# A change to a kernel

A Trainium2 kernel in raw Bass. Each change is traced through the code before it is run; then its result is given, and at the end why.

## The inputs

From the reference program:

~~~python
D_MODEL = 1024
BATCH = 1
SEQ = 1024
DEPTH = 1
RET_HEADS = 4
RET_HEAD_DIM = 128
RET_WIDTH = RET_HEADS * RET_HEAD_DIM
RET_CHUNK = 128
SWA_Q_HEADS = 8
SWA_KV_HEADS = 2
SWA_HEAD_DIM = 64
SWA_WIDTH = SWA_Q_HEADS * SWA_HEAD_DIM
SWA_KV_WIDTH = SWA_KV_HEADS * SWA_HEAD_DIM
WINDOW = 128
MIX_WIDTH = RET_WIDTH + SWA_WIDTH
IN_COLS = 4 * RET_WIDTH + SWA_WIDTH + 2 * SWA_KV_WIDTH
ROPE_THETA = 10000.0
PEER_HEADS = 8
PEER_N_KEYS = 128
PEER_N_EXPERTS = PEER_N_KEYS * PEER_N_KEYS
PEER_QUERY_DIM = 256
PEER_HALF = PEER_QUERY_DIM // 2
PEER_TOPK = 16
PEER_TOKEN_BLOCK = 128
LN_EPS = 1e-5
GN_EPS = 1e-6
ALPHA = (2.0 * DEPTH) ** 0.25
BETA = (8.0 * DEPTH) ** -0.25
NEG_INF = -1e30
kernel_name = "hymba_retnet_swa_peer_deepnorm"
_drawn_inputs = setup_inputs
def setup_inputs(seed: int = 0) -> dict:
    key = jax.random.key(seed)
    ks = jax.random.split(key, 13)
    f32 = jnp.float32
    col_scale = jnp.concatenate([
        jnp.ones((2 * RET_WIDTH,), f32),
        jnp.full((RET_WIDTH,), BETA, f32),
        jnp.ones((RET_WIDTH,), f32),
        jnp.ones((SWA_WIDTH + SWA_KV_WIDTH,), f32),
        jnp.full((SWA_KV_WIDTH,), BETA, f32),
    ])
    x = jax.random.normal(ks[0], (BATCH, SEQ, D_MODEL), f32)
    w_in = jax.random.normal(ks[1], (DEPTH, D_MODEL, IN_COLS), f32) * (D_MODEL ** -0.5) * col_scale
    ret_gn_w = 1.0 + 0.02 * jax.random.normal(ks[2], (DEPTH, RET_WIDTH), f32)
    swa_sinks = 0.5 * jax.random.normal(ks[3], (DEPTH, SWA_Q_HEADS), f32)
    w_out = jax.random.normal(ks[4], (DEPTH, MIX_WIDTH, D_MODEL), f32) * (MIX_WIDTH ** -0.5) * BETA
    ln1_w = 1.0 + 0.02 * jax.random.normal(ks[5], (DEPTH, D_MODEL), f32)
    ln1_b = 0.02 * jax.random.normal(ks[6], (DEPTH, D_MODEL), f32)
    w_pq = jax.random.normal(ks[7], (DEPTH, D_MODEL, PEER_HEADS * PEER_QUERY_DIM), f32) * (D_MODEL ** -0.5)
    peer_sub_keys = jax.random.normal(ks[8], (DEPTH, PEER_HEADS, 2, PEER_N_KEYS, PEER_HALF), f32) * (PEER_HALF ** -0.5)
    peer_u = jax.random.normal(ks[9], (DEPTH, PEER_N_EXPERTS, D_MODEL), f32) * (D_MODEL ** -0.5) * BETA
    peer_v = jax.random.normal(ks[10], (DEPTH, PEER_N_EXPERTS, D_MODEL), f32) * BETA
    ln2_w = 1.0 + 0.02 * jax.random.normal(ks[11], (DEPTH, D_MODEL), f32)
    ln2_b = 0.02 * jax.random.normal(ks[12], (DEPTH, D_MODEL), f32)
    return {"x": x, "w_in": w_in, "ret_gn_w": ret_gn_w, "swa_sinks": swa_sinks, "w_out": w_out,
            "ln1_w": ln1_w, "ln1_b": ln1_b, "w_pq": w_pq, "peer_sub_keys": peer_sub_keys,
            "peer_u": peer_u, "peer_v": peer_v, "ln2_w": ln2_w, "ln2_b": ln2_b}
def setup_inputs(seed=0):
    import zlib
    import numpy as np
    out = dict(_drawn_inputs(seed))
    spreads = {}
    factors = {'ret_gn_w': 5.7, 'swa_sinks': 8.0, 'ln2_w': 2.829, 'ln2_b': 2.887}
    for name, (base, spread) in spreads.items():
        noise = np.random.default_rng([zlib.crc32(name.encode()), seed]).standard_normal(out[name].shape)
        drawn = base * np.exp(spread * noise) if base else spread * noise
        out[name] = __import__('jax').numpy.asarray(drawn.astype(out[name].dtype))
    for name, factor in factors.items():
        out[name] = (out[name] * factor).astype(out[name].dtype)
    return out
~~~

## The kernel

This version passes the check below. Parts that the changes do not touch are left out, as marked.

~~~python
from contextlib import ExitStack
import itertools
import numpy as np
import concourse.bass as bass
from concourse import mybir
F32 = mybir.dt.float32
F32R = mybir.dt.float32r
U32 = mybir.dt.uint32
ACT = mybir.ActivationFunctionType
ALU = mybir.AluOpType
AX = mybir.AxisListType
P = 128
D = 1024
T = 1024
KT = D // P
TB = T // P
RH, RD = 4, 128
RW = RH * RD
QH, KVH, SD = 8, 2, 64
G = QH // KVH
SW, SKV = QH * SD, KVH * SD
COLS = 4 * RW + SW + 2 * SKV
ALPHA = 2.0 ** 0.25
LN_EPS, GN_EPS = 1e-5, 1e-6
PH, NK, TOPK = 8, 128, 16
PAIRS = 2 * PH
NEG = -1e30
LOWEST = -3.0e38
GROUP = 4
GT = 32
NG = NK // GROUP
GB = 2
XU = 64
DB = TB - GB
DT = DB * P
UB = 3
ZB = TB - UB
ZT = ZB * P
def bc(ap, axis, n):
    v = ap.unsqueeze(axis)
    shape = list(v.shape)
    shape[axis] = n
    return v.to_broadcast(shape)
def wait(eng, sem, value):
    if not isinstance(value, int) or value > 0:
        eng.wait_ge(sem, value)
def turns(eng, n, turn, last=1):
    turn(0)
    with eng.Fori(1, n - last) as i:
        turn(i)
    for i in range(n - last, n):
        turn(i)
class Chain:
    def __init__(self, eng, sem):
        self.eng, self.sem, self.n = eng, sem, 0
    def link(self, ins):
        self.n += 1
        ins.then_inc(self.sem, 1)
        self.eng.wait_ge(self.sem, self.n)
    def restart(self):
        self.eng.wait_ge(self.sem, self.n)
        self.eng.sem_clear(self.sem)
        self.n = 0
def memory(nc, ctx):
    def sb(name, shape, dt=F32):
        return ctx.enter_context(nc.sbuf_tensor(name, shape, dt))
    def bank(name):
        return ctx.enter_context(nc.psum_tensor(name, [P, 512], F32))
    def sem(name):
        return ctx.enter_context(nc.semaphore(name))
    return sb, bank, sem
def carve_late(room, *shapes):
    ends = list(itertools.accumulate([int(np.prod(shape)) for shape in shapes], initial=0))
    return [part(room.late[:, a:b], shape) for a, b, shape in zip(ends, ends[1:], shapes)]
def part(piece, shape):
    names = "abc"[:len(shape)]
    return piece.rearrange(f"p ({' '.join(names)}) -> p {' '.join(names)}", **dict(zip(names, shape)))
def project(nc, d, room):
    chunks = [("rot", 0, 512), ("rot", 512, 512), ("copy", 1024, 512), ("silu", 1536, 512),
              ("rot64", 2048, 512), ("kv", 2560, 256)]
    NB = 4
    OUT = 3
    WAVE = 3
    HALF = T // 2
    with ExitStack() as ctx:
        sb, bank, sem = memory(nc, ctx)
# ... lines 87 to 107 left out
        def finished(n):
            return (res_act, sum(by_act[:n + 1])) if by_act[n] else (res_dve, n + 1 - sum(by_act[:n + 1]))
# ... lines 110 to 171 left out
                def split_w(c, k):
                    w = chunks[c][2]
                    act.wait_ge(w_here[k], 16 * (c + 1))
                    if c >= 2:
                        act.wait_ge(tile_done, TB * (c - 1))
                    nc.scalar.activation(w_hi[:, c % 2, k, 0:w], w_raw[:, k, 0:w], ACT.Copy).then_inc(w_his, 1)
# ... lines 178 to 194 left out
            def _(pool):
                for c, (_, _, w) in enumerate(chunks):
                    for k in range(KT):
                        pool.wait_ge(w_his, c * KT + k + 1)
                        nc.gpsimd.tensor_tensor(w_lo[:, c % 2, k, 0:w], w_raw[:, k, 0:w],
                                                w_hi[:, c % 2, k, 0:w].bitcast(F32), ALU.subtract).then_inc(w_los, 1)
# ... lines 201 to 203 left out
                def rotate(src, out, cos, sin, heads, half):
                    n = heads * 2 * half
                    s4 = src.rearrange("p (h a f) -> p h a f", h=heads, a=2)
                    c4 = t_cos[:, 0:n].rearrange("p (h a f) -> p h a f", h=heads, a=2)
                    n4 = t_sin[:, 0:n].rearrange("p (h a f) -> p h a f", h=heads, a=2)
                    o4 = out.rearrange("p (h a f) -> p h a f", h=heads, a=2)
                    cosb = bc(bc(cos, 1, 2), 1, heads)
                    sinb = bc(bc(sin, 1, 2), 1, heads)
                    nc.vector.tensor_tensor(c4, s4, cosb, ALU.mult)
                    chain.link(nc.vector.tensor_tensor(n4, s4, sinb, ALU.mult))
                    chain.link(nc.vector.tensor_tensor(o4[:, :, 0], c4[:, :, 0], n4[:, :, 1], ALU.subtract))
                    return nc.vector.tensor_tensor(o4[:, :, 1], c4[:, :, 1], n4[:, :, 0], ALU.add)
# ... lines 216 to 244 left out
        sb, _, sem = memory(nc, ctx)
# ... lines 246 to 258 left out
        self.picked_g, self.z_rows = self.carve(UB, PH * TOPK), self.carve(UB, PH * TOPK)
# ... lines 260 to 278 left out
    def carve(self, *shape):
        n = int(np.prod(shape))
        piece = self.room[:, self.taken:self.taken + n]
        self.taken += n
        return part(piece, shape)
def attend(nc, d, hT_hi, hT_lo, room, spent):
    with ExitStack() as ctx:
        sb, bank, sem = memory(nc, ctx)
# ... lines 287 to 310 left out
        RQ, RK, SQ, SK = b[3], b[4], b[5], b[0]
        RS, Y, KV = b[4], b[5], b[4]
        PV, YT, MIX, HT = b[0], b[1:3], b[6:8], b[6:8]
# ... lines 314 to 332 left out
        def parts(i):
            return not (isinstance(i, int) and i == TB), not (isinstance(i, int) and i == 0)
        with nc.Block() as block:
# ... lines 336 to 339 left out
                def load_qk(i):
                    for c in (slice(0, 2 * RW), slice(4 * RW, COLS - SKV)):
                        sp.dma_start(pj[:, c], proj[i][:, c]).then_inc(qk_here, 16)
                def load_v(i):
                    for c in (slice(2 * RW, 4 * RW), slice(COLS - SKV, COLS)):
                        sp.dma_start(pj[:, c], proj[i][:, c]).then_inc(v_here, 16)
                def load_wo(k):
                    sp.dma_start(wo_raw[k % 4][:], d["w_out"][:, k]).then_inc(wo_here[k % 4], 16)
# ... lines 348 to 383 left out
                def project_out(i, a):
                    c = slice(a * 512, (a + 1) * 512)
                    for k in range(KT):
                        nc.tensor.matmul(MIX[a][:], yT_hi[:, k], wo_hi[:, k, c], start=(k == 0), stop=False)
                        nc.tensor.matmul(MIX[a][:], yT_hi[:, k], wo_lo[:, k, c], start=False, stop=False)
                        last = nc.tensor.matmul(MIX[a][:], yT_lo[:, k], wo_hi[:, k, c],
                                                start=False, stop=(k == KT - 1))
                    last.then_inc(mixed, 1)
# ... lines 392 to 477 left out
                def split_wo(ks):
                    for k in ks:
                        act.wait_ge(wo_here[k % 4], 16 * (k // 4 + 1))
                        nc.scalar.activation(wo_hi[:, k], wo_raw[k % 4][:], ACT.Copy).then_inc(wo_his, 1)
# ... lines 482 to 513 left out
            def _(pool):
                def split_wo(ks):
                    for k in ks:
                        pool.wait_ge(wo_his, k + 1)
                        nc.gpsimd.tensor_tensor(wo_lo[:, k], wo_raw[k % 4][:], wo_hi[:, k].bitcast(F32),
                                                ALU.subtract).then_inc(wo_los, 1)
                def turn(i):
# ... lines 521 to 537 left out
                    if back:
                        pool.wait_ge(lvar_here, i)
                        nc.gpsimd.tensor_tensor(l_rstd[:], l_var[:], minus_half[:, 0:1], ALU.pow).then_inc(lrstd_here, 1)
                    if front:
                        pool.wait_ge(var_here, i + 1)
                        nc.gpsimd.tensor_tensor(gn_rstd[:], gn_var[:], minus_half[:], ALU.pow).then_inc(rstd_here, 1)
                        if not back:
                            split_wo(range(4, KT))
                            pool.wait_ge(norm_here, 48)
                nc.gpsimd.memset(minus_half[:], -0.5).then_inc(own_pool, 1)
                pool.wait_ge(own_pool, 1)
                for past in spent:
                    pool.sem_clear(past)
                pool.wait_ge(const_here, 16 * 5)
                turns(pool, TB + 1, turn)
            @block.vector
            def _(v):
                chain = Chain(v, own)
                link = chain.link
                def turn(i):
                    front, back = parts(i)
                    if front:
                        wait(v, kept, i)
                        v.wait_ge(qkT, 4 * i + 2)
                        nc.vector.tensor_copy(rkT[:].rearrange("p h t -> p (h t)"), RK[:]).then_inc(q_evac_v, 1)
# ... lines 563 to 648 left out
class TopK:
    KEPT = [(0, 2, 16), (2, 2, 8), (4, 4, 4), (8, 8, 2)]
# ... lines 651 to 668 left out
    def top16(self, link, values, left, out, index):
        nc = self.nc
        link(nc.vector.max(out[:, 0:8], values))
        nc.vector.max_index(index[:, 0:8], out[:, 0:8], values)
        link(nc.vector.match_replace(left, out[:, 0:8], values, LOWEST))
        link(nc.vector.max(out[:, 8:16], left))
        link(nc.vector.max_index(index[:, 8:16], out[:, 8:16], left))
    def side(self, link, p, b, h, scores):
        self.top16(link, scores, self.s_left[:, p], self.top[:, p], self.top_i[:, b % 2, p, h])
# ... lines 678 to 691 left out
    def gaps(self, b):
        best = self.best[:, b % 2]
        return self.nc.vector.tensor_tensor(self.gap[:, b % 2], best, bc(best[:, :, 0], 2, TOPK), ALU.subtract)
# ... lines 695 to 711 left out
    def match(self, link, at):
        nc = self.nc
        rows = self.ab[:, :, at:at + 2].rearrange("p a h k -> p a (h k)")
        link(nc.vector.tensor_tensor(self.pick[:], bc(rows, 3, TOPK),
                                     bc(bc(self.places[:], 1, 2 * TOPK), 1, 2), ALU.is_equal))
# ... lines 717 to 731 left out
    def exp(self, b):
        return self.nc.scalar.activation(self.gap_e[:, b % 2], self.gap[:, b % 2], ACT.Exp)
    def gates(self, link, b):
        nc = self.nc
        link(nc.vector.tensor_reduce(self.gap_sum[:], self.gap_e[:, b % 2], AX.X, ALU.add))
        link(nc.vector.reciprocal(self.gap_r[:], self.gap_sum[:]))
        link(nc.vector.tensor_tensor(self.found[:, b % 2, 2], self.gap_e[:, b % 2], bc(self.gap_r[:], 2, TOPK), ALU.mult))
class ExpertTiles:
    def __init__(self, nc, ctx, room):
        sb, _, sem = memory(nc, ctx)
        self.ident, self.iota = room.ident, room.iota
        self.h_own = room.carve(D)
# ... lines 744 to 752 left out
    def hi(self, e):
        self.nc.scalar.activation(self.u_hi[e][:], self.u_raw[e][:], ACT.Copy).then_inc(self.u_hi_in[e], 1)
    def lo(self, e):
        self.nc.gpsimd.tensor_tensor(self.u_lo[e][:], self.u_raw[e][:], self.u_hi[e][:].bitcast(F32),
                                     ALU.subtract).then_inc(self.u_lo_in[e], 1)
def score(nc, d, hT_hi, hT_lo, tk, tiles, ahead):
    HT = T // 2
    with ExitStack() as ctx:
        sb, bank, sem = memory(nc, ctx)
# ... lines 762 to 776 left out
        with nc.Block() as block:
            @block.sync
            def _(sp):
                def load(h):
                    for p in range(2):
                        wait(sp, w_los, 2 * h - 1 + p)
                        sp.dma_start(w_raw[p], d["w_pq"][2 * h + p]).then_inc(w_here[p], 16)
                sp.dma_start(keysT[:], d["keysT"]).then_inc(keys_here, 16)
# ... lines 785 to 792 left out
            def _(pe):
                def query(h, p, a):
                    if a == 0:
                        pe.wait_ge(w_los, 2 * h + p + 1)
                    c = slice(a * HT, (a + 1) * HT)
                    for k in range(KT):
                        nc.tensor.matmul(q_ps[p][a][:], w_hi[p][:, k], hT_hi[:, k, c], start=(k == 0), stop=False)
                        nc.tensor.matmul(q_ps[p][a][:], w_hi[p][:, k], hT_lo[:, k, c], start=False, stop=False)
                        last = nc.tensor.matmul(q_ps[p][a][:], w_lo[p][:, k], hT_hi[:, k, c],
                                                start=False, stop=(k == KT - 1))
                    last.then_inc(q_done, 1)
                def scores(h, p):
                    for a in range(2):
                        pe.wait_ge(q_act, 4 * h + 2 * p + a + 1)
                        wait(pe, s_act, 4 * h)
                        for n in range(4):
                            tb = 4 * a + n
                            last = nc.tensor.matmul(s_ps[p][a][:, n * P:(n + 1) * P], qT[p][:, tb * P:(tb + 1) * P],
                                                    keysT[:, bass.ds(2 * h + p, 1), :].rearrange("p a k -> p (a k)"),
                                                    start=True, stop=True)
                        last.then_inc(s_done, 1)
                def turn(h):
                    query(h, 0, 0)
                    query(h, 0, 1)
                    query(h, 1, 0)
                    if isinstance(h, int) and h == 0:
                        pe.wait_ge(keys_here, 16)
                    scores(h, 0)
                    query(h, 1, 1)
                    scores(h, 1)
                turns(pe, PH, turn)
            @block.scalar
            def _(act):
                def split_w(h, p):
                    act.wait_ge(w_here[p], 16 * h + 16)
                    wait(act, q_done, 4 * h - 2 + 2 * p)
                    nc.scalar.activation(w_hi[p][:], w_raw[p], ACT.Copy).then_inc(w_his, 1)
                def query(h, p, a):
                    act.wait_ge(q_done, 4 * h + 2 * p + a + 1)
                    nc.scalar.activation(qT[p][:, a * HT:(a + 1) * HT], q_ps[p][a][:], ACT.Copy).then_inc(q_act, 1)
                def scores(h, p, a):
                    act.wait_ge(s_done, 4 * h + 2 * p + a + 1)
                    wait(act, s_stored, 16 * h)
                    wait(act, s_taken, h)
                    nc.scalar.activation(s_out[:, 4 * a:4 * a + 4, p], s_ps[p][a][:].rearrange("p (t k) -> p t k", k=NK),
                                         ACT.Copy).then_inc(s_act, 1)
                def turn(h):
                    last = isinstance(h, int) and h == PH - 1
# ... lines 841 to 861 left out
            @block.gpsimd
            def _(pool):
                pool.wait_ge(tiles.u_hi_in[0], 1)
                tiles.lo(0)
            @block.vector
# ... lines 867 to 869 left out
                def split_w(h, p):
                    v.wait_ge(w_his, 2 * h + p + 1)
                    nc.vector.tensor_tensor(w_lo[p][:], w_raw[p], w_hi[p][:].bitcast(F32),
                                            ALU.subtract).then_inc(w_los, 1)
                def search(h, b):
                    for p in range(2):
                        tk.side(link, p, b, h, tk.s_cp[:, b, p])
                    tk.pairs(link, b, h)
                    if h % 2:
                        tk.decode(link, b, h - 1, 2)
                        tk.match(link, 0)
                        tk.weigh(link, b, h // 2)
# ... lines 882 to 900 left out
def experts_in(nc, d, hT_hi, hT_lo, tk, tiles, ahead):
    CUT = ZT - 2 * P
    Q = PH // 2
    RING, EARLY = 6, 4
    PIECES = [(kind, h) for h in range(PH) for kind in (0, 1, "pairs")]
# ... lines 906 to 908 left out
    TOPK_SLOTS = 28
    DOTS = UB * PH * TOPK - XU
    SLOTS = 32
    PER_TURN = [34, 40, 34, 34, 34, 34, 62, 48]
    GATE_SLOTS = [SLOTS - 2] * (DB - 1) + [21]
    GATE_BLOCKS = list(range(UB, TB)) + list(range(GB, UB))
    DOT_BLOCKS = [0] + list(range(GB, UB)) + list(range(1, GB))
    FIRST = TB - DB
    PRODUCTS_AT = [28, 28, 29, 29, 30, 31][:ZB]
    with ExitStack() as ctx:
        sb, bank, sem = memory(nc, ctx)
# ... lines 920 to 926 left out
        rows_in = ahead.rows + ahead.v_raw
        rows_in = rows_in + [sb(f"u_rows{i}", [P, D]) for i in range(RING - len(rows_in))]
        h_own = tiles.h_own
        z_first, z_rest = [bank(f"z_first{e}") for e in range(2)], bank("z_rest")
        z_ps = [[z_first[e][:, 0:CUT], z_rest[:, e * 2 * P:(e + 1) * 2 * P]] for e in range(2)]
        h_ps = ctx.enter_context(nc.psum_tensor("h_ps", [P, D], F32))
        g_ps = [ctx.enter_context(nc.psum_tensor(f"g_ps{g}", [P, 4, NK], F32)) for g in range(2)]
        near = ctx.enter_context(nc.psum_tensor("near", [P, 512], F32))
# ... lines 935 to 943 left out
        hot_in = [sem(f"hot_in{g}") for g in range(2)]
        hot_g_in = [sem(f"hot_g_in{g}") for g in range(2)]
        g_done = [sem(f"g_done{g}") for g in range(2)]
        g_read = [sem(f"g_read{g}") for g in range(2)]
        g_stored = [sem(f"g_stored{b}") for b in range(2)]
        picked_in, h_here, h_taken = sem("picked_in"), sem("h_own_here"), sem("h_own_taken")
        late_gelu = sem("late_gelu")
        row_here = [sem(f"u_row_here{i}") for i in range(RING)]
        row_used = sem("u_row_used")
        own = sem("own_dve4")
        def own_rows(s, k):
            first, end = 8 if s == 0 else 0, 3 * SLOTS // 4 if s == TB - 1 else SLOTS
            n = end - first
            at = [sum(PER_TURN[:s]) + PER_TURN[s] * min(max(j - first, 0), n) // n for j in (k, k + 1)]
            return range(at[0], at[1])
        def pieces_at(k):
            n = len(PIECES)
            return PIECES[n * k // TOPK_SLOTS:n * (k + 1) // TOPK_SLOTS] if k < TOPK_SLOTS else []
        def steps_at(s, k):
            if s < FIRST or k < 1:
                return range(0)
            n, first = GATE_SLOTS[s - FIRST], SLOTS * (s - FIRST)
            k = min(k - 1, n)
            return range(first + SLOTS * k // n, first + SLOTS * min(k + 1, n) // n)
        def chunk(gm):
            return Q * (GATE_BLOCKS[gm // Q] - GB) + gm % Q
        LAST = GATE_BLOCKS[-1] - GB
        last_chunks = slice(Q * LAST, Q * LAST + Q)
        other_chunks = slice(0, Q * LAST) if LAST else slice(Q, Q * DB)
        with nc.Block() as block:
            @block.sync
            def _(sp):
                scores = d["scores"].rearrange("n h p k -> (n h) p k")
                gates = d["gates"].rearrange("c e i t -> e c (i t)")
                sp.wait_ge(ahead.h_out, 16 * TB)
                sp.dma_start(h_own[:], d["h"][DOT_BLOCKS[0]]).then_inc(h_here, 16)
                sp.wait_ge(ahead.s_stored, 16 * PH)
                moved = 1
                for m in range(Q * TB):
                    for j in range(2):
                        if m < Q * (TB - 2):
                            x = 2 * (m % 2) + j
                            wait(sp, s_taken[x], m // 2)
                            sp.dma_start(s_in[x][:], scores[2 * m + j + 2 * PH].rearrange(
                                "p (a k) -> p a k", a=2)).then_inc(s_here[x], 16)
                        for e in range(2):
                            if 2 * m + j:
                                sp.wait_ge(u_lo_in[e], 2 * m + j)
                                sp.dma_start(u_raw[e][:], d["uT"][4 * m + 2 * j + e]).then_inc(u_here[e], 16)
                    if moved < UB and own_rows(m // Q, m % Q * 8).start > PH * TOPK * (moved - 1):
                        sp.wait_ge(h_taken, moved)
                        sp.dma_start(h_own[:], d["h"][DOT_BLOCKS[moved]]).then_inc(h_here, 16)
                        moved += 1
                    n = m - Q * (TB - 1)
                    if n == 0:
                        sp.wait_ge(found_in, TB - 2)
                        sp.wait_ge(h_taken, UB)
                        for e in range(2):
                            sp.wait_ge(z_stored[e], 16 * 2)
                        sp.dma_start(ahead.z_in[:], d["z"].rearrange("n e t -> e n t")[:, 0:GROUP]).then_inc(ahead.z_here, 16)
                    elif n == 1:
                        for b in range(2):
                            sp.wait_ge(g_stored[b], 16 * Q * (DB - 1) // 2)
                        sp.dma_start(ahead.g_in[:, other_chunks], gates[:, other_chunks, 0:GROUP * GT]
                                     ).then_inc(ahead.g_here, 16)
                    elif n == 3:
                        sp.wait_ge(row_used, DOTS)
                        for e in range(2):
                            sp.dma_start(ahead.v_raw[e][:], d["v"][e]).then_inc(ahead.v_here[e], 16)
                        for b in range(2):
                            sp.wait_ge(g_stored[b], 16 * Q * DB // 2)
                        sp.dma_start(ahead.g_in[:, last_chunks], gates[:, last_chunks, 0:GROUP * GT]
                                     ).then_inc(ahead.g_here, 16)
                        for e in range(2):
                            sp.wait_ge(z_stored[e], 16 * 4)
                        sp.dma_start(ahead.g_in1[:], gates[:, :, GROUP * GT:2 * GROUP * GT]).then_inc(ahead.z1_here, 16)
# ... lines 1020 to 1024 left out
            def _(pe):
                pe.wait_ge(const_here, 16)
                def z_half(tile, a):
                    e, i = tile % 2, tile // 2
                    if a == 0:
                        pe.wait_ge(u_lo_in[e], i + 1)
                        wait(pe, z_read[e], 2 * i)
                    else:
                        wait(pe, z_read[1 - e], 2 * ((tile + 1) // 2))
                    cols = slice(UB * P, UB * P + CUT) if a == 0 else slice(UB * P + CUT, T)
                    o = z_ps[e][a]
# ... lines 1036 to 1040 left out
                def gates(step):
                    g = step % 2
                    pe.wait_ge(hot_g_in[g], step // 2 + 1)
                    wait(pe, g_read[g], step // 2)
                    for t in range(4):
                        last = nc.tensor.matmul(g_ps[g][:, t], hot[g][:, 1, t], hot1_g[g][:, t], start=True, stop=True)
                    last.then_inc(g_done[g], 1)
                for s in range(TB):
                    for k in range(SLOTS):
# ... lines 1050 to 1052 left out
                        if k == 0 and s >= FIRST:
                            b = GATE_BLOCKS[s - FIRST]
                            pe.wait_ge(found_in, b - 1 if b >= UB else TB - 1)
                            wait(pe, g_read[0], SLOTS // 2 * (s - FIRST))
                            for n in range(3):
                                src = tk.found[:, b % 2, n].rearrange("p h k -> p (h k)") if b >= UB else kept[:, n]
# ... lines 1059 to 1061 left out
            def _(act):
                def split_u(tile):
                    e, i = tile % 2, tile // 2
                    act.wait_ge(u_here[e], 16 * (i + 1))
                    wait(act, z_done[e], 2 * i)
                    tiles.hi(e)
                def scale_hot(step):
                    g, t0 = step % 2, 4 * (step % SLOTS)
                    act.wait_ge(hot_in[g], step // 2 + 1)
                    for t in range(4):
                        last = nc.scalar.activation(hot1_g[g][:, t], hot[g][:, 0, t], ACT.Copy,
                                                    scale=gT[:, t0 + t:t0 + t + 1])
                    last.then_inc(hot_g_in[g], 1)
                def take_gates(step):
                    g, gm, n = step % 2, step // 8, step % 8
                    b = gm % 2
                    act.wait_ge(g_done[g], step // 2 + 1)
                    if n == 0:
                        wait(act, g_stored[b], 16 * (gm // 2))
                    nc.scalar.activation(g_sb[b][:, :, 4 * n:4 * n + 4].rearrange("p i t -> p t i"), g_ps[g][:],
                                         ACT.Copy).then_inc(g_read[g], 1)
                    if n == 7:
                        act.wait_ge(g_read[0], 4 * gm + 4)
                        act.wait_ge(g_read[1], 4 * gm + 4)
                        act.dma_start(d["gates"][chunk(gm)], g_sb[b][:]).then_inc(g_stored[b], 16)
                for s in range(TB):
                    for k in range(SLOTS):
                        tile, a = s * SLOTS // 2 + k // 2, k % 2
                        e, i = tile % 2, tile // 2
                        if a == 0 and tile < NK - 1:
                            split_u(tile + 1)
                        act.wait_ge(z_done[e], 2 * i + a + 1)
                        if a == 0:
                            wait(act, z_stored[e], 16 * i)
                        c = slice(0, CUT) if a == 0 else slice(CUT, ZT)
                        nc.scalar.activation(z_sb[e][:, c], z_ps[e][a], ACT.Gelu).then_inc(z_read[e], 1)
# ... lines 1098 to 1101 left out
                            act.wait_ge(gaps, 1)
                            tk.exp(0).then_inc(exps, 1)
                        if s < TB - 2 and k == TOPK_SLOTS - 1:
                            act.wait_ge(gaps, s + 3 if s else 2)
                            tk.exp(s + 2).then_inc(exps, 1)
                        if s == 0 and k == SLOTS - 1:
                            act.wait_ge(gaps, 3)
                            tk.exp(1).then_inc(exps, 1)
                        if UB > GB and s == TB - 2 and k == SLOTS - 6:
                            act.wait_ge(row_used, 2 * PH * TOPK)
                            nc.scalar.activation(kept[:, 2], ahead.z_rows[:, GB], ACT.Gelu).then_inc(late_gelu, 1)
                        for step in steps_at(s, k):
                            scale_hot(step)
                        for step in steps_at(s, k - 1):
                            take_gates(step)
                for e in range(2):
                    act.wait_ge(z_stored[e], 16 * NK // 2)
                    act.wait_ge(g_stored[e], 16 * Q * DB // 2)
            @block.gpsimd
            def _(pool):
                def split_u(tile):
                    e, i = tile % 2, tile // 2
                    pool.wait_ge(u_hi_in[e], i + 1)
                    tiles.lo(e)
                def gather(i):
                    b, slot, r = DOT_BLOCKS[i // (PH * TOPK)], i % (PH * TOPK), i % RING
                    if slot == 0:
                        pool.wait_ge(picked_in, i // (PH * TOPK) + 1)
                    wait(pool, row_used, i - RING + 1)
                    nc.gpsimd.indirect_dma_start(
                        out=rows_in[r][:], out_offset=None, in_=d["u"],
                        in_offset=bass.IndirectOffsetOnAxis(ap=ahead.picked[:, b, slot:slot + 1], axis=0)
                    ).then_inc(row_here[r], 16)
                for s in range(TB):
                    for k in range(SLOTS):
                        tile = s * SLOTS // 2 + k // 2
                        if k % 2 == 0 and tile < NK - 1:
                            split_u(tile + 1)
                        if s == 0 and k == 4:
                            pool.wait_ge(ahead.s_stored, 16 * PH)
                        if s == 0 and 4 <= k < 4 + EARLY:
                            gather(k - 4)
                        for i in own_rows(s, k):
                            if i + EARLY < DOTS:
                                gather(i + EARLY)
            @block.vector
            def _(v):
                chain = Chain(v, own)
# ... lines 1150 to 1153 left out
                def keep_picked(b):
                    found = tk.found[:, b % 2].rearrange("p a h k -> p a (h k)")
                    nc.vector.tensor_copy(ahead.picked_g[:, b], found[:, 2])
                    if b >= GB:
                        nc.vector.tensor_copy(kept[:, 0:2], found[:, 0:2])
                    link(nc.vector.scalar_tensor_tensor(ahead.picked[:, b], found[:, 0], float(NK), found[:, 1],
                                                        ALU.mult, ALU.add))
                    nc.vector.engine_nop().then_inc(picked_in, 1)
# ... lines 1162 to 1179 left out
                            nc.vector.engine_nop().then_inc(s_taken[x], 1)
                def make_hot(step):
                    g, t0 = step % 2, 4 * (step % SLOTS)
                    wait(v, g_done[g], step // 2)
                    nc.vector.tensor_tensor(hot[g][:], bc(bc(iota_ps, 1, 4), 1, 2), bc(iT[:, :, t0:t0 + 4], 3, NK),
                                            ALU.is_equal).then_inc(hot_in[g], 1)
                def dot(i):
                    b, slot, r = DOT_BLOCKS[i // (PH * TOPK)], i % (PH * TOPK), i % RING
                    v.wait_ge(row_here[r], 16 * (i // RING + 1))
                    wait(v, row_used, i)
                    if slot == 0:
                        v.wait_ge(h_here, 16 * (i // (PH * TOPK) + 1))
                        link(nc.vector.tensor_copy(h_ps[:], h_own[:]))
                        nc.vector.engine_nop().then_inc(h_taken, 1)
                    nc.vector.tensor_tensor_reduce(rows_in[r][:], rows_in[r][:], h_ps[:], 1.0, 0.0, ALU.mult, ALU.add,
                                                   ahead.z_rows[:, b, slot:slot + 1]).then_inc(row_used, 1)
                def first_product(t):
                    c = slice(t * P, (t + 1) * P)
                    v.wait_ge(ahead.g_here, 32)
                    v.wait_ge(ahead.z_here, 16)
                    zs = ahead.z_in[:, :, c].rearrange("p i (c t) -> p i c t", t=GT)
                    gs = ahead.g_in[:, Q * (t + UB - GB):Q * (t + UB - GB) + Q].rearrange("p c (i t) -> p i c t", t=GT)
                    nc.vector.tensor_tensor(zs, zs, gs, ALU.mult).then_inc(ahead.prod_in, 1)
                def last_head(b, n):
                    if n < 2:
                        tk.side(link, n, b, PH - 1, tk.s_cp[:, b, n])
                    elif n == 2:
                        tk.pairs(link, b, PH - 1, near)
                        tk.gaps(b).then_inc(gaps, 1)
                        tk.decode(link, b, PH - 2, 2, near)
                    else:
                        tk.match(link, 0)
                        tk.weigh(link, b, Q - 1, near)
# ... lines 1213 to 1217 left out
                for s in range(TB):
                    for k in range(SLOTS):
# ... lines 1220 to 1232 left out
                                    keep_picked(s + 2)
                                nc.vector.engine_nop().then_inc(found_in, 1)
                            if s == 0 and k >= TOPK_SLOTS:
                                last_head(1, k - TOPK_SLOTS)
                            if s == 1 and k == 0:
                                v.wait_ge(exps, 3)
                                tk.gates(link, 1)
                                keep_picked(1)
                        for i in own_rows(s, k):
                            dot(i)
                        if UB > GB and s == TB - 2 and k == SLOTS - 2:
                            v.wait_ge(late_gelu, 1)
                            link(nc.vector.tensor_tensor(kept[:, 2], kept[:, 2], ahead.picked_g[:, GB], ALU.mult))
                            nc.vector.engine_nop().then_inc(found_in, 1)
                        if s == TB - 1:
                            for t in range(ZB):
                                if PRODUCTS_AT[t] == k:
                                    first_product(t)
                        if k % 8 == 7:
                            chain.restart()
def experts_out(nc, d, ahead):
    RING, EARLY = 4, 3
    SLOTS = PH * TOPK
    DOT, PLAIN = SLOTS - XU, XU
    items = [item for n in range(XU) for item in (("v", 0, n), ("u", 1, DOT + n))]
    items += [("v", 0, n) for n in range(PLAIN, SLOTS)] + [("v", 1, n) for n in range(SLOTS)]
    ROWS = len(items)
    of_block = [[i for i, (table, b, _) in enumerate(items) if table == "v" and b == own] for own in range(GB)]
    dots = [i for i, (table, _, _) in enumerate(items) if table == "u"]
    with ExitStack() as ctx:
        sb, bank, sem = memory(nc, ctx)
# ... lines 1264 to 1269 left out
        rows_in = ahead.rows + [sb("v_rows", [P, D])] + ahead.late_rows
# ... lines 1271 to 1285 left out
        row_here = [sem(f"v_row_here{i}") for i in range(RING)]
        row_used = sem("v_row_used")
# ... lines 1288 to 1290 left out
        BANKS = 2 * DB
        SKIP = UB - GB
        HELD = (0, DB - 1)
        CYCLED = list(range(1, DB - 1))
        LAST = len(CYCLED) - 1
        def order(r):
            if r == 0:
                return [HELD[0], *CYCLED[:2], HELD[1], *CYCLED[2:]]
            return [HELD[0], *(CYCLED[::-1] if r % 2 else CYCLED), HELD[1]]
        def run(r, s):
            return LAST * r + (LAST - CYCLED.index(s) if r % 2 else CYCLED.index(s))
        def banks(r, s):
            first = 2 * HELD.index(s) if s in HELD else 4 + 2 * (run(r, s) % 2)
            return y_ps[first:first + 2]
        def opens(r, s):
            return r == 0 or (s not in HELD and run(r, s) > LAST * r)
        def closes(r, s):
            return r == NG - 1 or (s not in HELD and run(r, s) < LAST * (r + 1))
        def raw(r, i):
            return ahead.late_rows[i - 2] if r == 0 and i >= 2 else v_raw[i % 2]
        def made(r):
            return order(max(r - 1, 0))
        def tokens(s):
            return slice(s * P, (s + 1) * P)
        def z_cols(s):
            return slice((s - SKIP) * P, (s - SKIP + 1) * P)
        def gate_view(r, s):
            return g_in[r % 2][:, 4 * s:4 * s + 4].rearrange("p c (i t) -> p i c t", t=GT)
        def z_view(r, s):
            return z_in[r % 2][:, :, z_cols(s)].rearrange("p i (c t) -> p i c t", t=GT)
        def a_view(a, s):
            return a[:, :, tokens(s)].rearrange("p i (c t) -> p i c t", t=GT)
        def rows_of(r):
            return range(ROWS * max(r - 2, 0) // (NG - 3), ROWS * max(r - 1, 0) // (NG - 3)) if r < NG - 1 else range(0)
        DOTS_DONE = next(r for r in range(NG) if rows_of(r).stop > dots[-1])
        def spread(r, s):
            mine = rows_of(r)
            at = [len(mine) * k // DB for k in (s, s + 1)]
            return mine[at[0]:at[1]]
        finish_order = list(range(GB)) + [GB + s for s in order(NG - 1)]
        with nc.Block() as block:
            @block.sync
            def _(sp):
                def load_z(r):
                    p = r % 2
                    sp.dma_start(z_in[p][:], d["z"].rearrange("(r i) e t -> r e i t", i=GROUP)[r]).then_inc(z_here[p], 16)
                    sp.dma_start(g_in[p][:], d["gates"].rearrange("c e (r i) t -> r e c (i t)", i=GROUP)[r]).then_inc(
                        z_here[p], 16)
                def load_v(r):
                    for i in range(GROUP):
                        wait(sp, v_lo_in[i % 2], 1 if r == 1 and i < 2 else 2 * r + i // 2)
                        sp.dma_start(v_raw[i % 2][:], d["v"][GROUP * r + i]).then_inc(v_here[i % 2], 16)
                def load_h(blocks, here):
                    sp.dma_start(y[:, blocks], d["h"].rearrange("n p c -> p n c")[:, blocks]).then_inc(here, 16)
# ... lines 1345 to 1360 left out
            def _(pe):
# ... lines 1362 to 1381 left out
                for r in range(NG):
                    for s in order(r)[0 if r else 4:]:
                        pe.wait_ge(a_lo_in, DB * r + made(r).index(s) + 1)
                        for a in range(2):
                            if s not in HELD and opens(r, s):
                                wait(pe, y_read, 2 * run(r, s) + a - 3)
                            turn(r, s, a, range(GROUP))
            @block.scalar
            def _(act):
                def hi(r, s):
                    n = made(r).index(s)
                    if s >= SKIP:
                        act.wait_ge(prod_in, ZB * r + (n if r else s) - SKIP + 1)
                    elif r == 0:
                        act.wait_ge(ahead.g_here, 32)
                    wait(act, y_done, BANKS * (r - 1) + 2 * n + 2)
                    nc.scalar.activation(a_view(a_hi, s), (z_view if s >= SKIP else gate_view)(r, s), ACT.Copy
                                         ).then_inc(a_hi_in, 1)
                def split_v(r, i):
                    if r == 0 and i >= 2:
                        act.wait_ge(ahead.late_v_here[i % 2], 16)
                    else:
                        act.wait_ge(v_here[i % 2], 16 * (2 * r + i // 2 if r else 1))
                    nc.scalar.activation(v_hi[r % 2][:, i], raw(r, i)[:], ACT.Copy).then_inc(v_hi_in[i % 2], 1)
                split_v(0, 0)
                hi(0, made(0)[0])
# ... lines 1408 to 1412 left out
                for s in made(0)[4:]:
                    hi(0, s)
                nc.scalar.activation(a_rows[:, 0], ahead.z_rows[:, 0], ACT.Gelu).then_inc(rows_gelu[0], 1)
                for r in range(1, NG):
                    p = r % 2
                    act.wait_ge(z_here[p], 32 * ((r + 1) // 2))
                    wait(act, y_done, BANKS * (r - 1))
                    for n, s in enumerate(made(r)):
                        if n < GROUP:
# ... lines 1422 to 1425 left out
                    if r == DOTS_DONE + 1:
                        act.wait_ge(row_used, dots[-1] + 1)
                        nc.scalar.activation(a_rows[:, 1], ahead.z_rows[:, 1], ACT.Gelu).then_inc(rows_gelu[1], 1)
            @block.gpsimd
            def _(pool):
                def gather(i):
                    table, b, slot = items[i]
                    wait(pool, row_used, i - RING + 1)
                    nc.gpsimd.indirect_dma_start(
                        out=rows_in[i % RING][:], out_offset=None,
                        in_=d["u"] if table == "u" else d["v"].rearrange("a b c -> (a b) c"),
                        in_offset=bass.IndirectOffsetOnAxis(ap=ahead.picked[:, b, slot:slot + 1], axis=0)
                    ).then_inc(row_here[i % RING], 16)
                nc.gpsimd.memset(minus_half[:], -0.5).then_inc(own_pool, 1)
                for r in range(NG):
                    mine = rows_of(r)
                    if r == 0:
                        for k in range(EARLY):
                            if k == 2:
                                pool.wait_ge(v_lo_in[0], 2)
                                pool.wait_ge(v_lo_in[1], 2)
                            gather(k)
                    for k in mine:
                        if k + EARLY < ROWS:
                            gather(k + EARLY)
                pool.wait_ge(own_pool, 1)
                for n, s in enumerate(finish_order):
                    pool.wait_ge(var_in, n + 1)
                    nc.gpsimd.tensor_tensor(rstd[:, s:s + 1], var[:, s:s + 1], minus_half[:], ALU.pow
                                            ).then_inc(rstd_in, 1)
            @block.vector
            def _(v):
# ... lines 1458 to 1473 left out
                def start_block(b):
                    v.wait_ge(rows_gelu[b], 1)
                    link(nc.vector.tensor_tensor(a_rows[:, b], a_rows[:, b], ahead.picked_g[:, b], ALU.mult))
                    link(nc.vector.tensor_scalar(y[:, b], y[:, b], ALPHA, None, ALU.mult))
                def add_row(i):
                    _, b, slot = items[i]
                    v.wait_ge(row_here[i % RING], 16 * (i // RING + 1))
                    if slot:
                        v.wait_ge(row_used, of_block[b][slot - 1] + 1)
                    nc.vector.scalar_tensor_tensor(y[:, b], rows_in[i % RING][:], a_rows[:, b, slot:slot + 1], y[:, b],
                                                   ALU.mult, ALU.add).then_inc(row_used, 1)
                def dot_row(i):
                    _, b, slot = items[i]
                    rows = rows_in[i % RING][:]
                    v.wait_ge(row_here[i % RING], 16 * (i // RING + 1))
                    nc.vector.tensor_tensor_reduce(rows, rows, y[:, b], 1.0, 0.0, ALU.mult, ALU.add,
                                                   ahead.z_rows[:, b, slot:slot + 1]).then_inc(row_used, 1)
                def product(r, s):
                    v.wait_ge(z_here[r % 2], 32 * ((r + 1) // 2))
                    nc.vector.tensor_tensor(z_view(r, s), z_view(r, s), gate_view(r, s), ALU.mult).then_inc(prod_in, 1)
                def lo(r, s):
                    v.wait_ge(a_hi_in, DB * r + made(r).index(s) + 1)
                    nc.vector.tensor_tensor(a_view(a_lo, s), (z_view if s >= SKIP else gate_view)(r, s),
                                            a_view(a_hi, s).bitcast(F32), ALU.subtract).then_inc(a_lo_in, 1)
# ... lines 1498 to 1513 left out
                def split_v(r, i):
                    v.wait_ge(v_hi_in[i % 2], 2 * r + i // 2 + 1)
                    nc.vector.tensor_tensor(v_lo[r % 2][:, i], raw(r, i)[:], v_hi[r % 2][:, i].bitcast(F32),
                                            ALU.subtract).then_inc(v_lo_in[i % 2], 1)
# ... lines 1518 to 1526 left out
                for r in range(1, NG):
                    for n, s in enumerate(made(r)):
# ... lines 1529 to 1541 left out
                        for i in spread(r, n):
# ... lines 1543 to 1545 left out
                            if i == of_block[1][0]:
                                v.wait_ge(row_used, dots[-1] + 1)
                                start_block(1)
                            add_row(i)
                        if r == NG - 1 and 1 <= n <= GB:
                            v.wait_ge(row_used, of_block[n - 1][-1] + 1)
                            finish(n - 1)
                    lo(r, made(r)[-1])
# ... lines 1554 to 1560 left out
def build(nc, d):
    with ExitStack() as ctx:
        ahead = Ahead(nc, ctx)
        spent = project(nc, d, ahead)
        with ExitStack() as inner:
            hT_hi = inner.enter_context(nc.sbuf_tensor("hT_hi", [P, KT, T], F32R))
            hT_lo = inner.enter_context(nc.sbuf_tensor("hT_lo", [P, KT, T], F32R))
# ... lines 1568 to 1576 left out
    def rope(dim):
        inv = f(1.0) / (f(10000.0) ** (np.arange(0, dim, 2, dtype=f) / f(dim)))
        ang = pos[:, None] * inv[None, :]
        both = np.stack([np.cos(ang), np.sin(ang)], axis=1).astype(f)
        return np.ascontiguousarray(both.reshape(TB, P, 2, dim // 2).transpose(1, 0, 2, 3))
# ... lines 1582 to 1597 left out
def rows(a):
    return np.ascontiguousarray(np.broadcast_to(a, (P,) + a.shape))
def kernel(x, w_in, ret_gn_w, swa_sinks, w_out, ln1_w, ln1_b, w_pq, peer_sub_keys,
# ... lines 1601 to 1607 left out
    def slices(w):
        return np.ascontiguousarray(w.reshape(KT, P, -1).transpose(1, 0, 2))
# ... lines 1610 to 1628 left out
    d = {n: nc.dram_tensor(f"in_{n}", t.shape, F32, kind="ExternalInput").ap() for n, t in arrays.items()}
    for n, shape in (("proj", (T, COLS)), ("h", (TB, P, D)), ("scores", (TB, PH, P, 2 * NK)),
                     ("z", (NK, P, ZT)), ("gates", (DT // GT, P, NK, GT))):
        d[n] = nc.dram_tensor(n, shape, F32, kind="Internal").ap()
    d["out"] = nc.dram_tensor("out", (T, D), F32, kind="ExternalOutput").ap()
# ... lines 1634 to 1637 left out
~~~

## The check

Each version is built for the chip and then run in the instruction-level simulator with its race detector on. The run must end, and the outputs must be finite and agree with the reference within bounds. A version can fail by a data race, a semaphore race, a deadlock, NaN or inf, wrong values, a read of memory that it has not written, or a refusal by the build. The simulator fills memory that was never written with NaN and refuses most reads of bytes that still belong to an earlier tile.

## Change 1, to the kernel above

~~~diff
--- before.py
+++ after.py
@@ -950,12 +950,20 @@
         late_gelu = sem("late_gelu")
         row_here = [sem(f"u_row_here{i}") for i in range(RING)]
         row_used = sem("u_row_used")
+        products, summed = sem("pool_products"), sem("act_summed")
         own = sem("own_dve4")
         def own_rows(s, k):
             first, end = 8 if s == 0 else 0, 3 * SLOTS // 4 if s == TB - 1 else SLOTS
             n = end - first
             at = [sum(PER_TURN[:s]) + PER_TURN[s] * min(max(j - first, 0), n) // n for j in (k, k + 1)]
             return range(at[0], at[1])
+        def by_pool(i):
+            return i < sum(PER_TURN[:6]) and i % 5 == 3 and 2 < i % (PH * TOPK) < 104
+        def pool_before(i):
+            return sum(by_pool(j) for j in range(i))
+        def finished(eng, i):
+            wait(eng, row_used, i - pool_before(i))
+            wait(eng, summed, pool_before(i))
         def pieces_at(k):
             n = len(PIECES)
             return PIECES[n * k // TOPK_SLOTS:n * (k + 1) // TOPK_SLOTS] if k < TOPK_SLOTS else []
@@ -990,8 +998,9 @@
                             if 2 * m + j:
                                 sp.wait_ge(u_lo_in[e], 2 * m + j)
                                 sp.dma_start(u_raw[e][:], d["uT"][4 * m + 2 * j + e]).then_inc(u_here[e], 16)
-                    if moved < UB and own_rows(m // Q, m % Q * 8).start > PH * TOPK * (moved - 1):
+                    if moved < UB and own_rows(m // Q, m % Q * 8).start > PH * TOPK * moved - 16:
                         sp.wait_ge(h_taken, moved)
+                        sp.wait_ge(summed, pool_before(PH * TOPK * moved))
                         sp.dma_start(h_own[:], d["h"][DOT_BLOCKS[moved]]).then_inc(h_here, 16)
                         moved += 1
                     n = m - Q * (TB - 1)
@@ -1007,7 +1016,7 @@
                         sp.dma_start(ahead.g_in[:, other_chunks], gates[:, other_chunks, 0:GROUP * GT]
                                      ).then_inc(ahead.g_here, 16)
                     elif n == 3:
-                        sp.wait_ge(row_used, DOTS)
+                        finished(sp, DOTS)
                         for e in range(2):
                             sp.dma_start(ahead.v_raw[e][:], d["v"][e]).then_inc(ahead.v_here[e], 16)
                         for b in range(2):
@@ -1084,6 +1093,11 @@
                         act.wait_ge(g_read[0], 4 * gm + 4)
                         act.wait_ge(g_read[1], 4 * gm + 4)
                         act.dma_start(d["gates"][chunk(gm)], g_sb[b][:]).then_inc(g_stored[b], 16)
+                def sum_row(i):
+                    b, slot, r = DOT_BLOCKS[i // (PH * TOPK)], i % (PH * TOPK), i % RING
+                    act.wait_ge(products, pool_before(i) + 1)
+                    nc.scalar.activation(rows_in[r][:], rows_in[r][:], ACT.Copy,
+                                         accum_out=ahead.z_rows[:, b, slot:slot + 1]).then_inc(summed, 1)
                 for s in range(TB):
                     for k in range(SLOTS):
                         tile, a = s * SLOTS // 2 + k // 2, k % 2
@@ -1108,12 +1122,15 @@
                             act.wait_ge(gaps, 3)
                             tk.exp(1).then_inc(exps, 1)
                         if UB > GB and s == TB - 2 and k == SLOTS - 6:
-                            act.wait_ge(row_used, 2 * PH * TOPK)
+                            finished(act, 2 * PH * TOPK)
                             nc.scalar.activation(kept[:, 2], ahead.z_rows[:, GB], ACT.Gelu).then_inc(late_gelu, 1)
                         for step in steps_at(s, k):
                             scale_hot(step)
                         for step in steps_at(s, k - 1):
                             take_gates(step)
+                        for i in own_rows(s, k):
+                            if by_pool(i):
+                                sum_row(i)
                 for e in range(2):
                     act.wait_ge(z_stored[e], 16 * NK // 2)
                     act.wait_ge(g_stored[e], 16 * Q * DB // 2)
@@ -1127,16 +1144,24 @@
                     b, slot, r = DOT_BLOCKS[i // (PH * TOPK)], i % (PH * TOPK), i % RING
                     if slot == 0:
                         pool.wait_ge(picked_in, i // (PH * TOPK) + 1)
-                    wait(pool, row_used, i - RING + 1)
+                    finished(pool, max(i - RING + 1, 0))
                     nc.gpsimd.indirect_dma_start(
                         out=rows_in[r][:], out_offset=None, in_=d["u"],
                         in_offset=bass.IndirectOffsetOnAxis(ap=ahead.picked[:, b, slot:slot + 1], axis=0)
                     ).then_inc(row_here[r], 16)
+                def multiply_row(i):
+                    r = i % RING
+                    pool.wait_ge(row_here[r], 16 * (i // RING + 1))
+                    pool.wait_ge(h_here, 16 * (i // (PH * TOPK) + 1))
+                    nc.gpsimd.tensor_tensor(rows_in[r][:], rows_in[r][:], h_own[:], ALU.mult).then_inc(products, 1)
                 for s in range(TB):
                     for k in range(SLOTS):
                         tile = s * SLOTS // 2 + k // 2
                         if k % 2 == 0 and tile < NK - 1:
                             split_u(tile + 1)
+                        for i in own_rows(s, k):
+                            if by_pool(i):
+                                multiply_row(i)
                         if s == 0 and k == 4:
                             pool.wait_ge(ahead.s_stored, 16 * PH)
                         if s == 0 and 4 <= k < 4 + EARLY:
@@ -1186,7 +1211,7 @@
                 def dot(i):
                     b, slot, r = DOT_BLOCKS[i // (PH * TOPK)], i % (PH * TOPK), i % RING
                     v.wait_ge(row_here[r], 16 * (i // RING + 1))
-                    wait(v, row_used, i)
+                    wait(v, row_used, i - pool_before(i))
                     if slot == 0:
                         v.wait_ge(h_here, 16 * (i // (PH * TOPK) + 1))
                         link(nc.vector.tensor_copy(h_ps[:], h_own[:]))
@@ -1239,7 +1264,8 @@
                                 tk.gates(link, 1)
                                 keep_picked(1)
                         for i in own_rows(s, k):
-                            dot(i)
+                            if not by_pool(i):
+                                dot(i)
                         if UB > GB and s == TB - 2 and k == SLOTS - 2:
                             v.wait_ge(late_gelu, 1)
                             link(nc.vector.tensor_tensor(kept[:, 2], kept[:, 2], ahead.picked_g[:, GB], ALU.mult))
~~~

### Trace

1. Hunks in order.
 - Semaphores `products` and `summed` are added, with helpers `by_pool`, `pool_before` and `finished`.
 - SP loads `h_own` for the next block later, and also waits on `summed`.
 - SP's wait before `v_raw` at `n == 3` becomes `finished(sp, DOTS)`.
 - ACT gains `sum_row`: an in-place Copy of `rows_in[r]` with `accum_out` into one column of `ahead.z_rows`.
 - ACT's wait before the late Gelu becomes `finished(act, 256)`.
 - ACT calls `sum_row` at the end of each slot.
 - Pool's gather waits on both counters, and `multiply_row` multiplies `rows_in[r]` by `h_own`.
 - DVE's `dot` uses a reduced count and skips the items of `by_pool`.

2. Which items move? `PER_TURN` prefix sums are 34, 74, 108, 142, 176, 210, 272, 320. `by_pool` takes i < 210, i % 5 == 3, and i % 128 from 3 to 103. Block 0 gives 3, 8, ..., 103, which is 21 items. The second block gives 133, 138, ..., 208, which is 16 items. The total is 37, so `summed` ends at 37 and `row_used` at 320 - 37 = 283. Slot 0 of a block never moves, so DVE still performs every `h_ps` copy and every `h_taken` increment.

3. Can a gather overwrite a row still in use? `finished(pool, max(i - RING + 1, 0))` covers items 0 to i - 6. For i = 9 the argument is 4: `row_used` 3 (items 0, 1, 2) and `summed` 1 (item 3). The slot's former user is item 3, so its ACT sum has completed. For i = 214 the argument is 209: 37 items precede it, so the waits are `row_used` 172 and `summed` 37, and former user 208 is covered. For i = 0 both waits vanish, as they should. DVE alone increments `row_used` and ACT alone increments `summed`, each for its items in order, so a threshold cannot be met by some other item.

4. Is `row_here[r]` still unambiguous? Pool waits `16 * (i // RING + 1)` for a moved item; item 3 waits 16 on slot 3. Gather 9 on that semaphore is issued only after `summed` reached 1, hence after the DMA for item 3 had landed in full. The Trainium skill's page on DMA warns about two in-flight transfers sharing one semaphore; here each slot has one in flight. DVE skips the wait for item 3, and its next wait on the slot, 32 for item 9, cannot be met early.

5. The chain for a moved row: the DMA lands, Pool multiplies and increments `products`, ACT waits `pool_before(i) + 1`, reads and writes the row, then increments `summed`. Item 3 waits 1, item 8 waits 2, item 208 waits 37. The semaphore sits on the multiply itself, so it marks completion on all Pool cores. Copying a row onto itself is ordered inside one instruction. Does the Pool multiply follow earlier Pool writes? The previous writer of the row is a DMA, not another Pool instruction, and its completion is awaited.

6. Who else writes `z_rows`? DVE writes the other columns, four bytes each, and ACT writes only column `slot` of a moved item. No column is written by both. The accumulator result is the sum over 1024 elements in fp32, matching what `tensor_tensor_reduce` gave except for rounding order. The operands of Pool's multiply are both SBUF, `rows_in[r]` and `h_own`, with `[P, D]` shape; `h_ps`, a PSUM tensor Pool may not touch, stays with DVE. The Trainium skill lists an accumulator output among ScalarE's features that work alike with any table; that `accum_out` stores rather than adds to old bytes is not stated there, a small remaining risk.

7. Can `h_own` be replaced under Pool? SP now waits `h_taken >= 1` and `summed >= 21` before loading the second block, and `h_taken >= 2` and `summed >= 37` before the third. Every multiply reading the old contents is followed by its ACT sum, so these waits also close Pool's reads. In the other direction, `multiply_row(133)` waits `h_here` 32, which needs the second load, and item 3 waits 16. At `n == 0` SP fills `z_in`; the moved reads of `h_own` ended before the third load on the same SP queue, so any shared room is ordered too.

8. Does the later load deadlock? The condition is `start > 128 * moved - 16`. For moved = 1, at m = 12 `own_rows(3, 0).start` is 108 and fails against 112; at m = 13, k = 8, it is 116 and fires. SP got there after `u_lo_in[1] >= 27`, tile 53, which Pool makes at s = 3, k = 8. Item 128 belongs to k = 19, since 108 + 34 * 19 // 32 = 128. The sums awaited end at item 103, in turn 2. No engine must pass k = 19 for SP to issue the load. For moved = 2, at m = 26, s = 6, k = 16, the start is 210 + 31 = 241 > 240; item 256 falls at k = 24. Its needed sums end at 208, in turn 5. No cycle in either case.

9. Is there a cycle among Pool, ACT and DVE? A slot holds at most two items: turn 1 gives 40 / 32 and turn 6 gives 62 / 32. Pool multiplies item i before issuing this slot's later gathers, but gather i was issued with item i - 4, in an earlier slot. In turn 0, gathers 0 to 3 go out at k = 4 to 7 and item 3 comes at k = 10. That gather needed items up to i - 6 done, slots earlier again. ACT calls `sum_row` last in its slot, after the `hi` of `split_u` that Pool waits for in that slot. ACT's `take_gates` uses steps of k - 1, and the exponential waits are for DVE work at the same or an earlier slot. So no printed wait reaches forward in slots; some of DVE's top-k lines are left out and are unchanged.

10. DVE's `wait(v, row_used, i - pool_before(i))`: item 4 waits 3, and exactly items 0, 1 and 2 incremented it. Item 128 waits 128 - 21 = 107, so all DVE reads of `h_ps` are complete before the copy overwrites it. The skipped items never read `h_ps`.

11. The readers at the end: the late Gelu reads `z_rows[:, 2]`, items 128 to 255, after `row_used` 219 and `summed` 37. It runs at s = 6, k = 26, while item 255 is dotted by k = 23. SP at `n == 3` waits 283 and 37 before overwriting `v_raw`. Both equal the totals of step 2, so both can be met and cover all rows. `z_rows[:, 0]` is read in `experts_out` after these waits and the end of the block.

12. Weighing: the riskiest new access is Pool's read of `h_own` against SP's reload, closed by `sp.wait_ge(summed, pool_before(PH * TOPK * moved))`. The row reuse is closed by `finished` in `gather`. No printed line leads to a failure; the residue is the builder's treatment of `accum_out` and the lines left out. The forecast is a pass.

Verdict before the run: it passes the check (chance of passing: 86 in 100).

### Result

The version passed the check. It also gave the right result on a Trainium2 chip.

## Why change 1 passed

A near version deadlocked:

~~~text
DeadlockException: Deadlock detected!
simulate(): machine quiescent with 7 timeline(s) still parked — deadlock:
  Core 0: ACT waits for SP, SP waits for DVE, DVE waits for PE, PE waits for ACT.
  The program has branches, so an instruction said to be still to come may never run.
  Core 0: ACT is stuck at I-14703 (EventSemaphore, just before kernel.py:754): u_here0 (Sem187) is 864 and must be >= 880. SP I-4655 (DMACopy, kernel.py:1000) would add 16, but comes 2 instructions after I-4652, where SP is stuck; 9 more instructions would add to it.
[cut]
~~~

From that version to this one:

~~~diff
--- before.py
+++ after.py
@@ -959,5 +959,5 @@
             return range(at[0], at[1])
         def by_pool(i):
-            return i < sum(PER_TURN[:6]) and i % 5 == 3 and i % (PH * TOPK) < 104
+            return i < sum(PER_TURN[:6]) and i % 5 == 3 and 2 < i % (PH * TOPK) < 104
         def pool_before(i):
             return sum(by_pool(j) for j in range(i))
~~~

The risky place is which dots leave DVE. In `dot`, `slot == 0` does more than a dot: it copies `h_own` to `h_ps` and increments `h_taken`. Items 0, 128 and 256 start the blocks, and 128 % 5 == 3. The term `2 < i % (PH * TOPK)` keeps item 128 on DVE. It is the only item that term removes.

Without it `multiply_row` and `sum_row` handle item 128, and neither touches `h_taken`. The count stays at 1 until `dot(256)`. SP's reload at m = 26, where the start is 241 > 240, waits for 2. `dot(256)` first waits `h_here` 48, which that reload supplies.

The message fits: `u_here0` at 864 is 54 loads, exactly those up to m = 26, with 9 more after the next. ACT needs 880, tile 108, whose split is at s = 6, k = 22. DVE waits for PE, likely before `dot(256)` at k = 24. The printed message does not name SP's semaphore, but SP stands between its loads of m = 26 and m = 27, and there `h_taken` is the only semaphore raised by DVE that the printed SP code waits on.

The rule comes from the code: an increment attached to an item must still run when the item moves to another engine, or every wait that counts it must use a reduced count, as with `row_used`. The near version's stale `h_ps` for the second block's DVE dots is a further fault by the code, not run to its end.

The trace in hindsight. Step 2 decided it: "Slot 0 of a block never moves, so DVE still performs every `h_ps` copy and every `h_taken` increment." It did not note that 128 % 5 == 3, so that only the lower bound keeps this true. Step 8 placed the third load correctly at m = 26 but did not follow `h_taken >= 2` back to item 128. The counts 21, 16, 37, 283, 107, 172 and 219 recount correctly. Step 6 left open whether `accum_out` stores or adds to old bytes; the right result in the simulator and on the chip settles that for this use. Steps 9 and 12 rested partly on left-out lines; the run shows no cycle there.

To carry over. When some items of a loop move to other engines by a modulus test, evaluate the test at each item that also carries a copy or a semaphore increment, here 0, 128 and 256, and confirm that those side effects still run.
